# A change to a kernel

A Trainium2 kernel in raw Bass. Each change is traced through the code before it is run; then its result is given, and at the end why.

## The inputs

From the reference program:

~~~python
D_MODEL = 1024
BATCH = 1
SEQ = 1024
DEPTH = 4
N_MIXERS = 3
D_PLE = 256
RMS_EPS = 1e-6
LN_EPS = 1e-5
NEG_INF = -1e30
GDN_HEAD_DIM = 128
GDN_HEADS = D_MODEL // GDN_HEAD_DIM
GDN_WIDTH = GDN_HEADS * GDN_HEAD_DIM
GDN_CONV = 4
GDN_CHUNK = 64
GDN_IN = 4 * GDN_WIDTH + 2 * GDN_HEADS
CC_WIDTH = D_MODEL
CC_CONV = 31
CC_IN = 3 * CC_WIDTH
SWA_HEAD_DIM = 64
SWA_Q_HEADS = D_MODEL // SWA_HEAD_DIM
SWA_KV_HEADS = SWA_Q_HEADS // 8
SWA_GROUP = SWA_Q_HEADS // SWA_KV_HEADS
SWA_WIDTH = SWA_Q_HEADS * SWA_HEAD_DIM
SWA_KV_WIDTH = SWA_KV_HEADS * SWA_HEAD_DIM
SWA_WINDOW = 128
SWA_BLOCK = 128
SWA_IN = 2 * SWA_WIDTH + 2 * SWA_KV_WIDTH
REL_BUCKETS = 32
REL_MAX_DIST = 128
N_GDN_LAYERS = (DEPTH + 2) // 3
N_CC_LAYERS = (DEPTH + 1) // 3
N_SWA_LAYERS = DEPTH // 3
kernel_name = 'hybrid_gdn_conformer_swa_trunk'
~~~

The reference program's inputs, by name, type and shape:

~~~text
x: float32 [1, 1024, 1024]
p: float32 [4, 1, 1024, 256]
norm_g: float32 [4, 1024]
ple_w_gate: float32 [4, 1024, 1024]
ple_w_proj: float32 [4, 256, 1024]
rel_bias: float32 [32, 16]
gdn_w_in: float32 [2, 1024, 4112]
gdn_conv_w: float32 [2, 4, 3072]
gdn_A_log: float32 [2, 8]
gdn_dt_bias: float32 [2, 8]
gdn_norm_g: float32 [2, 128]
gdn_w_out: float32 [2, 1024, 1024]
cc_w_in: float32 [1, 1024, 3072]
cc_dw_w: float32 [1, 31, 1024]
cc_dw_b: float32 [1, 1024]
cc_ln_g: float32 [1, 1024]
cc_ln_b: float32 [1, 1024]
cc_w_out: float32 [1, 1024, 1024]
swa_w_in: float32 [1, 1024, 2304]
swa_q_norm_g: float32 [1, 64]
swa_k_norm_g: float32 [1, 64]
swa_sinks: float32 [1, 16]
swa_w_out: float32 [1, 1024, 1024]
~~~

## The kernel

This version passes the check below. Parts that the changes do not touch are left out, as marked.

~~~python
from contextlib import ExitStack
import numpy as np
import concourse.bass as bass
from concourse import mybir
F32 = mybir.dt.float32
F32R = mybir.dt.float32r
BF16 = mybir.dt.bfloat16
ALU = mybir.AluOpType
ACT = mybir.ActivationFunctionType
AX_X = mybir.AxisListType.X
P = 128
D = 1024
T = 1024
KT = D // P
HALF = 512
DEPTH = 4
# ... lines 17 to 19 left out
HEADS = 8
TAPS = 4
CHUNK = 128
NCHUNK = T // CHUNK
GROUP = 4
Z_EARLY = 32
LEVELS = 7
# ... lines 27 to 31 left out
HD = 64
# ... lines 33 to 38 left out
OUT = KT
# ... lines 40 to 44 left out
        self.eng, self.sem, self.base, self.n = eng, sem, base, 0
# ... lines 46 to 51 left out
def build(nc, d):
    ctx = ExitStack()
    with ctx:
        psum = [ctx.enter_context(nc.psum_tensor(f"bank{b}", [P, HALF], F32)) for b in range(8)]
        PB = [psum[0:2], psum[2:4]]
        DB = psum[4:8]
        def at(name, offset, shape, dt=F32):
            return nc.alloc_sbuf_tensor_at(name, [P] + shape, dt, offset=offset)
        S0 = 16512
        w_raw = [at(f"w_raw{j}", S0 + 4096 * j, [KT, P]) for j in range(2)]
        w_hi = [at(f"w_hi{j}", S0 + 8192 + 4096 * j, [KT, P], F32R) for j in range(2)]
        w_lo = [at(f"w_lo{j}", S0 + 16384 + 4096 * j, [KT, P], F32R) for j in range(2)]
        A0 = S0 + 24576
        a_hi = at("a_hi", A0, [KT, T], F32R)
        a_lo = at("a_lo", A0 + 32768, [KT, T], F32R)
        X0 = A0 + 65536
        x_sb = at("x_sb", X0, [KT, T])
        B0 = X0 + 32768
        b_hi = at("b_hi", B0, [KT, T], F32R)
        b_lo = at("b_lo", B0 + 32768, [KT, T], F32R)
        M0 = B0 + 65536
        C0 = 229344 - 11872
        cur = [C0]
        def const(name, shape, dt=F32):
            n = int(np.prod(shape)) * (2 if dt == BF16 else 4)
            t = at(name, cur[0], shape, dt)
            cur[0] += (n + 31) // 32 * 32
            assert cur[0] <= 229344, (name, cur[0])
            return t
        ident = const("ident", [P])
        ident_r = const("ident_r", [P], F32R)
        cum_u = const("cum_u", [P])
        mask_t = const("mask_t", [P])
        ones = const("ones", [P])
        level_mask = const("level_mask", [LEVELS, P], BF16)
        strict = const("strict", [P], BF16)
        norm_g = const("norm_g", [DEPTH, KT])
# ... lines 89 to 93 left out
        KINDS = 7
        NGC, EG, NEG_EG, EDEC, EGL, BETA, GG = range(KINDS)
        tok = const("tok", [HEADS, KINDS, NCHUNK])
        hv = [const(f"hv{j}", [KINDS, NCHUNK]) for j in range(2)]
# ... lines 98 to 103 stand in the diff
        mhalf_e = const("mhalf_e", [NCHUNK])
        tq = const("tq", [NCHUNK])
        oss = const("oss", [NCHUNK])
# ... lines 107 to 114 left out
        eps = const("eps", [1])
# ... lines 116 to 123 stand in the diff
                self.pw_raw = at(name + "pw_raw", base + 8192, [KT, PLE_K, P])
# ... lines 125 to 130 left out
        in_a, in_b = (a_hi, a_lo), (b_hi, b_lo)
        emb_a, emb_b = Embedding("a_", A0), Embedding("b_", B0)
        PLACES = {"gdn": (in_b, in_a, emb_b), "swa": (in_b, in_a, emb_b), "cc": (in_a, in_b, emb_a)}
# ... lines 134 to 136 left out
        uc = at("uc", B0, [KT, T])
        cc_gate = at("cc_gate", B0 + 32768, [KT, T])
        shared = [at(f"shared{j}", B0 + 49152 + 4096 * j, [T]) for j in range(2)]
# ... lines 140 to 146 stand in the diff
        q_n = [at(f"q_n{j}", X0 + 16384 + 4096 * j, [T]) for j in range(2)]
# ... lines 148 to 159 left out
        vb = [at(f"vb{j}", B0 + 16384 * j + 8192, [T]) for j in range(2)]
        zb = [at(f"zb{j}", B0 + 16384 * j + 12288, [T]) for j in range(2)]
# ... lines 162 to 170 stand in the diff
        dt_m = [slot("dt_m", g, 2) for g in range(2)]
        m_m = [slot("m_m", g, 2, F32R) for g in range(2)]
# ... lines 173 to 178 stand in the diff
        r_v = [slot("r_v", g, 7) for g in range(2)]
# ... lines 180 to 184 left out
        sq_o = at("sq_o", G0 + 3 * 2048, [P])
# ... lines 186 to 197 left out
        flat = lambda t: t[:, :, :].rearrange("p a b -> p (a b)")
        conv_flat = conv_w[:, :, :, :, :].rearrange("p s h r t -> p (s h r t)")
        tok_flat = tok[:, :, :, :].rearrange("p h k c -> p (h k c)")
        CONSTS = {
            "c_ident": ident[:, :], "c_cum_u": cum_u[:, :], "c_mask_t": mask_t[:, :], "c_ones": ones[:, :],
            "c_masks": mask_stage[:, :, :].rearrange("p a b -> p (a b)"),
            "c_norm_g": norm_g[:, :, :].rearrange("p a b -> p (a b)"), "c_conv_w": conv_flat,
            "c_a_log": a_log[:, :, :, :].rearrange("p s h c -> p (s h c)"),
            "c_dt_b": dt_b[:, :, :, :].rearrange("p s h c -> p (s h c)"),
# ... lines 207 to 211 left out
        def sem(name):
            return ctx.enter_context(nc.semaphore(name))
        const_loaded = sem("const_loaded")
# ... lines 215 to 217 left out
        w_split = sem("w_split")
        tile_done = sem("tile_done")
        pb_free = [sem(f"pb_free{j}") for j in range(2)]
        x_tile_loaded = [sem(f"x_tile_loaded{k}") for k in range(KT)]
        sq_done = sem("sq_done")
        acc_done = sem("acc_done")
        stat_done = sem("stat_done")
        rstd_step = sem("rstd_step")
        hf_done = sem("hf_done")
        split_hi = sem("split_hi")
        split_lo = sem("split_lo")
# ... lines 229 to 231 left out
        x_stored = sem("x_stored")
# ... lines 233 to 239 left out
        def split_at(l, which, k):
            return 24 * l + 8 * which + k
# ... lines 242 to 256 left out
        tok_done = sem("tok_done")
# ... lines 258 to 266 left out
        sqrt_done = sem("sqrt_done")
# ... lines 268 to 273 stand in the diff
        dts_ready = sem("dts_ready")
        gram_done = sem("gram_done")
        nt_ready = sem("nt_ready")
        ntr_ready = sem("ntr_ready")
# ... lines 278 to 284 left out
        m_done = sem("m_done")
# ... lines 286 to 291 stand in the diff
        ks_done = sem("ks_done")
# ... lines 293 to 300 left out
        o_ready = sem("o_ready")
        oss_ready = sem("oss_ready")
# ... lines 303 to 307 left out
        o_written = sem("o_written")
# ... lines 309 to 316 left out
        mu_ready = sem("mu_ready")
# ... lines 318 to 323 stand in the diff
        gated_u = sem("gated_u")
# ... lines 325 to 354 left out
        def gdn_slot(l):
            return l // 3
        @block.sync
        def _(sp):
            def section(source, base, n):
                first = 0
                if base == 0:
                    for j in range(2):
                        sp.dma_start(flat(w_raw[j]), source[j]).then_inc(w_loaded[j], 16)
                    first = 1
                with sp.Fori(first, n // 2) as i:
                    for j in range(2):
# ... lines 367 to 372 stand in the diff
                section(d["w_" + mixer + "_out"][gdn_slot(l) if mixer == "gdn" else 0], TILE0[l] + LAYER_IN[l], OUT)
                section(d["w_gate"][l], TILE0[l] + LAYER_IN[l] + OUT, OUT)
        @block.gpsimd
        def _(pool):
# ... lines 377 to 449 left out
            def cc(l):
                pair0 = TILE0[l] // 2
                for n in range(LAYER_IN[l] // 2):
                    for j in range(2):
                        split_tile(pair0 + n + 1, j)
                    if n < KT:
                        for i in range(1, CC_SHARED):
                            pool.wait_ge(cc_product, CC_SHARED * n + i + 1)
                            if n or i > 1:
# ... lines 459 to 464 stand in the diff
                    nc.gpsimd.tensor_tensor(uc[:, k, :], uc[:, k, :], cc_gate[:, k, :], ALU.mult)\
# ... lines 466 to 479 left out
        def _(pe):
            PASSES = ((0, 0), (0, 1), (1, 0))
            def product(out, j, k, half, act, last):
                for n, (wl, al) in enumerate(PASSES):
                    mm = pe.matmul(out[:, :], (w_lo if wl else w_hi)[j][:, k, :],
# ... lines 485 to 490 stand in the diff
                    pe.wait_ge(pb_free[j], pair)
                for k in range(KT):
                    if lo_waits is not None:
                        pe.wait_ge(split_lo, lo_waits + k + 1)
                    for half in range(2):
                        mm = product(PB[j][half], j, k, half, act, k == KT - 1)
                mm.then_inc(tile_done, 1)
            def stats(value, weights):
                pe.wait_ge(acc_done, 7 * value)
                for half in range(2):
                    mm = pe.matmul(DB[half][:, :], weights[:, :], acc[:, half * HALF:(half + 1) * HALF],
                                   start=True, stop=True)
# ... lines 503 to 510 stand in the diff
            def embedding_product(l, n, j):
                em = PLACES[MIXER[l]][2]
                if not isinstance(n, int) or n >= 2:
                    pe.wait_ge(p_t_done, OUT * l + n - 1)
# ... lines 515 to 523 left out
            def embedding(l):
# ... lines 525 to 531 left out
# ... lines 532 to 538 stand in the diff
                        for m, (wl, al) in enumerate(PASSES):
                            mm = pe.matmul(DB[half][0:2 * HEADS, :], (wb_lo if wl else wb_hi)[:, k, :],
                                           (a_lo if al else a_hi)[:, k, half * HALF:(half + 1) * HALF],
# ... lines 542 to 548 stand in the diff
                                      ident[0:2 * HEADS, 0:2 * HEADS])
                mm.then_inc(ba_done, 1)
# ... lines 551 to 557 left out
                    def fill(n):
                        for _ in range(n):
                            s = sent[0]
                            if s == end:
                                return
                            r, half, k, m = s // 48, s % 48 // 24, s % 24 // 3, s % 3
                            j, pair = (r + 1) % 2, pair0 + 2 * h + 1 + r // 2 + r % 2
                            if s % 48 == 0:
                                pe.wait_ge(w_split, 2 * pair + j + 1)
                                pe.wait_ge(pb_free[j], pair)
                            wl, al = PASSES[m]
                            mm = pe.matmul(PB[j][half][:, :], (w_lo if wl else w_hi)[j][:, k, :],
                                           (a_lo if al else a_hi)[:, k, half * HALF:(half + 1) * HALF],
                                           start=(k == 0 and m == 0), stop=(k == KT - 1 and m == 2),
                                           skip_group_check=True)
                            if s % 48 == 47:
                                mm.then_inc(tile_done, 1)
                            sent[0] += 1
                    return fill
                def prepare(h, fill):
# ... lines 578 to 586 stand in the diff
                    pe.transpose(out, kq[p][:, n, 0, :], ident[:, :]).then_inc(kt_done, 1)
                def delta(h, j, last):
# ... lines 589 to 610 left out
                    for lv in range(LEVELS):
# ... lines 612 to 623 left out
                        for g in range(2):
# ... lines 625 to 638 left out
                            for c in range(GROUP):
                                mm = pe.matmul(DB[2 * g + 1][:, c * P:(c + 1) * P], p_m[g][:, c, :],
# ... lines 641 to 652 stand in the diff
                        pe.wait_ge(y_ready, 2 * hh + g + 1)
# ... lines 654 to 660 stand in the diff
                        g, c, e = n // GROUP, n % GROUP, NCHUNK * hh + n
                        if n == 0:
                            pe.wait_ge(tt_ready, 2 * hh + 2)
# ... lines 664 to 711 left out
            def cc(l):
                pair0 = TILE0[l] // 2
                def mean(n):
                    pe.wait_ge(cc_done, n + 1)
                    for half in range(2):
# ... lines 717 to 741 stand in the diff
# ... lines 742 to 746 left out
                def heads(n, j, kv, last):
                    sent = [0]
                    def fill(count):
                        if last:
                            return
                        for _ in range(count):
                            s = sent[0]
                            if s == 96:
                                return
                            r, half, k, m = s // 48, s % 48 // 24, s % 24 // 3, s % 3
                            if s % 48 == 0:
                                pe.wait_ge(w_split, 2 * (pair0 + n + 2) + r + 1)
                                pe.wait_ge(pb_free[r], pair0 + n + 2)
                                if r == 0:
                                    pe.wait_ge(nln_done, 2 * n + 4)
                            wl, al = PASSES[m]
                            mm = pe.matmul(PB[r][half][:, :], (w_lo if wl else w_hi)[r][:, k, :],
                                           (a_lo if al else a_hi)[:, k, half * HALF:(half + 1) * HALF],
                                           start=(k == 0 and m == 0), stop=(k == KT - 1 and m == 2),
                                           skip_group_check=True)
                            if s % 48 == 47:
                                mm.then_inc(tile_done, 1)
                            sent[0] += 1
# ... lines 770 to 802 left out
                    for b in range(NB + 3):
# ... lines 804 to 812 left out
                        if not last and b == NB - 1:
# ... lines 814 to 823 stand in the diff
                for half in range(2):
                    mean_square(1, half, DB)
                pe.wait_ge(pb_free[1], pair0 + 1)
# ... lines 827 to 851 left out
        def _(act):
            def halves(t, off=0):
# ... lines 854 to 861 stand in the diff
                if l == 0:
# ... lines 863 to 871 stand in the diff
                    nc.scalar.activation(halves(sqt)[half], DB[half][:, :], ACT.Ln,
                                         scale=1.0 / D, bias=eps[:, 0:1]).then_inc(rstd_step, 1)
                act.wait_ge(rstd_step, 3 * l + 2)
# ... lines 875 to 886 stand in the diff
                    act.dma_start(flat(x_sb), d["x_t"] if l == 0 else d["x_save"][l - 1]).then_inc(x_reloaded, 16)
# ... lines 888 to 893 left out
            def embedding(l):
# ... lines 895 to 917 left out
                if l + 1 < LAYERS:
# ... lines 919 to 924 stand in the diff
                to = d["out"] if l + 1 == LAYERS else d["x_save"][l]
                act.dma_start(to[:, n * T:(n + 1) * T], x_sb[:, n, :]).then_inc(x_stored, 16)
            def gdn(l):
# ... lines 928 to 967 left out
                def decay(h, j):
                    for g in range(2):
                        act.wait_ge(arg_ready, 2 * (h0 + h) + g + 1)
                        for c in range(GROUP):
                            n = GROUP * g + c
# ... lines 973 to 978 stand in the diff
                    for g in range(2):
                        act.wait_ge(nt_ready, 2 * hh + g + 1)
                        copy_hi(flat(nt_r[g]), flat(nt[g])).then_inc(ntr_ready, 1)
# ... lines 982 to 1000 left out
                    for n in range(NCHUNK):
# ... lines 1002 to 1012 left out
                        if not last:
                            if n == 2:
                                tanh(h + 1, 1)
# ... lines 1016 to 1029 stand in the diff
                evacuate(0, 0)
# ... lines 1031 to 1066 left out
            def cc(l):
# ... lines 1068 to 1090 left out
                def gate(n):
# ... lines 1092 to 1094 left out
                                                   ACT.Silu)
# ... lines 1096 to 1104 stand in the diff
                for half in range(2):
# ... lines 1106 to 1109 left out
                    gate(n)
# ... lines 1111 to 1117 stand in the diff
                act.wait_ge(cc_rstd_step, 2)
                nc.scalar.activation(cc_rstd[:, :], cc_sq[:, :], ACT.Exp, scale=-0.5).then_inc(cc_rstd_step, 1)
# ... lines 1120 to 1129 left out
            def swa(l):
# ... lines 1131 to 1175 left out
                def heads(n, j, last):
# ... lines 1177 to 1190 left out
                    if not last:
# ... lines 1192 to 1197 stand in the diff
                act.wait_ge(tile_done, base + 2)
# ... lines 1199 to 1222 left out
                heads(KT - 2, 0, False)
# ... lines 1224 to 1236 stand in the diff
                    gdn(l)
# ... lines 1238 to 1244 left out
        def _(dve):
# ... lines 1246 to 1252 left out
            nc.vector.tensor_copy(level_mask[:, :, :], mask_stage[:, 0:LEVELS, :])
# ... lines 1254 to 1259 stand in the diff
                    return
# ... lines 1261 to 1281 stand in the diff
                if MIXER[l] == "gdn":
                    for k in range(KT):
                        dve.wait_ge(split_hi, split_at(l, 1, k) + 1)
# ... lines 1285 to 1328 left out
            def gdn(l):
# ... lines 1330 to 1365 left out
                        .then_inc(conv_done if q == TAPS - 1 else conv_step, 1)
# ... lines 1367 to 1379 stand in the diff
                                            mask_t[:, :].unsqueeze(1).to_broadcast([P, GROUP, P]), ALU.add)\
# ... lines 1381 to 1390 left out
                def delta(h, j, last):
# ... lines 1392 to 1416 left out
                    for lv in range(LEVELS):
# ... lines 1418 to 1423 left out
                                                    ALU.mult).then_inc(p_ready, 1)
# ... lines 1425 to 1430 stand in the diff
# ... lines 1431 to 1433 left out
                        for g in range(2):
# ... lines 1435 to 1440 left out
                            else:
                                dve.wait_ge(m_done, e + 1)
                                nc.vector.tensor_tensor(flat(m_m[g]), flat(m_m[g]).bitcast(F32), DB[2 * g][:, :],
                                                        ALU.add).then_inc(m_ready, 1)
                    conv_next((1, 0), (1, 1))
# ... lines 1446 to 1457 stand in the diff
                        dve.wait_ge(ks_done, e + 1)
                        nc.vector.scalar_tensor_tensor(r4[:, :], DB[0][:, 0:P], v[:, NEG_EG, n:n + 1], r_v[g][:, c, :],
# ... lines 1460 to 1466 stand in the diff
                            nc.vector.scalar_tensor_tensor(state[:, :], state[:, :], v[:, EGL, n:n + 1], DB[3][:, 0:P],
                                                           ALU.mult, ALU.add).then_inc(s_ready, 1)
                        dve.wait_ge(op_done, e + 1)
                        nc.vector.tensor_tensor(o_g[g][:, c, :], DB[1][:, 0:P], qs_sb[:, :], ALU.add)\
# ... lines 1471 to 1478 stand in the diff
                    if not last:
# ... lines 1480 to 1522 left out
# ... lines 1523 to 1533 stand in the diff
                delta(HEADS - 2, 0, False)
# ... lines 1535 to 1587 left out
            def swa(l):
# ... lines 1589 to 1636 left out
                def heads(n, j, last):
# ... lines 1638 to 1649 left out
# ... lines 1650 to 1655 stand in the diff
# ... lines 1656 to 1687 left out
def _arrays(a):
# ... lines 1689 to 1709 left out
    out = {
# ... lines 1711 to 1727 left out
        "c_gdn_g": a["gdn_norm_g"].T,
    }
    return {k: np.ascontiguousarray(v) for k, v in out.items()}
LAYERS = DEPTH
MIXER = ["gdn", "cc", "swa", "gdn"]
SPILL = [False, True, True, False]
STREAM = TILE0[LAYERS]
# ... lines 1735 to 1753 left out
~~~

## The check

Each version is built for the chip and then run in the instruction-level simulator with its race detector on. The run must end, and the outputs must be finite and agree with the reference within bounds. A version can fail by a data race, a semaphore race, a deadlock, NaN or inf, wrong values, a read of memory that it has not written, or a refusal by the build. The simulator fills memory that was never written with NaN and refuses most reads of bytes that still belong to an earlier tile. The race detector takes semaphore waits and drains, with what follows from them, as order. Queue order serves between TensorE's matmuls and transposes, except in the row-tile case below; on another engine it does not order a compute instruction's write after an earlier compute instruction's read, whatever the distance. It also counts as data races, when nothing orders them, two engines on one PSUM bank and 32-partition quadrant, reads included; two matmuls from different row tiles of one tiling mode into one bank and quadrant; and two Pool instructions in which different Q7 cores both read or both write the same 16 partitions, the cores being counted from each operand's start partition. A wait on an engine's compute instruction covers its earlier compute instructions. Most reads of SBUF or PSUM bytes last written under another tensor's name are refused, padding included.

## Change 1, to the kernel above

~~~diff
--- before.py
+++ after.py
@@ -98,6 +98,9 @@
         cw = const("cw", [3, TAPS])
         ssk = const("ssk", [NCHUNK])
         ssq = const("ssq", [NCHUNK])
+        gg_hi = const("gg_hi", [NCHUNK], F32R)
+        gg_lo = const("gg_lo", [NCHUNK])
+        ones_r = const("ones_r", [P], F32R)
         c_tok = const("c_tok", [NCHUNK])
         sq_tk = const("sq_tk", [NCHUNK])
         half_e = const("half_e", [NCHUNK])
@@ -116,8 +119,9 @@
         ln_eps = const("ln_eps", [1])
         acc = at("acc", M0, [T])
         sqt = at("sqt", M0 + 4096, [T])
+        sqt2 = at("sqt2", M0 + 8192, [T])
         rstd = at("rstd", B0 + 16384, [T])
-        hf = [at(f"hf{j}", B0 + 20480 + 4096 * j, [T]) for j in range(2)]
+        hf = [at(f"hf{j}", B0 + 20480 + 4096 * j, [T]) for j in range(KT)]
         class Embedding:
             def __init__(self, name, base):
                 self.p_raw = at(name + "p_raw", base, [PLE_K, T])
@@ -140,7 +144,8 @@
         scaled_tap = [at(f"scaled_tap{j}", B0 + 57344 + 4096 * j, [T]) for j in range(2)]
         mu = at("mu", M0, [T])
         cc_sq = at("cc_sq", M0 + 4096, [T])
-        cc_rstd = at("cc_rstd", M0 + 8192, [T])
+        sq_sum = at("sq_sum", M0 + 8192, [T])
+        cc_rstd = at("cc_rstd", M0, [T])
         bias = at("bias", X0, [2, 2, 2 * WINDOW])
         k_pad = [at("k_pad0", B0 + 6 * 4096, [2, T]), at("k_pad1", X0 + 4096, [2, T])]
         v_tok = at("v_tok", X0 + 12288, [NB, P])
@@ -162,9 +167,10 @@
         G0 = B0 + 32768
         def slot(name, g, s, dt=F32):
             return at(f"{name}{g}", G0 + (g * 8 + s) * 2048, [GROUP, P], dt)
-        u_g = [slot("u_g", g, 0) for g in range(2)]
+        u_hi = [slot("u_hi", g, 0, F32R) for g in range(2)]
+        u_lo = [slot("u_lo", 1, 2 + g, F32R) for g in range(2)]
         p_m = [slot("p_m", g, 0, F32R) for g in range(2)]
-        y_m = [slot("y_m", g, 0) for g in range(2)]
+        y_m = [slot("y_m", g, 0, F32R) for g in range(2)]
         arg = [slot("arg", g, 1) for g in range(2)]
         nt_r = [slot("nt_r", g, 1, F32R) for g in range(2)]
         tt = [slot("tt", g, 1) for g in range(2)]
@@ -173,6 +179,7 @@
         dts = [slot("dts", g, 3) for g in range(2)]
         mt_m = [slot("mt_m", g, 3, F32R) for g in range(2)]
         nt = [slot("nt", g, 4) for g in range(2)]
+        nt_lo = [slot("nt_lo", g, 4, F32R) for g in range(2)]
         o_g = [slot("o_g", g, 4) for g in range(2)]
         p_t_m = [slot("p_t_m", g, 5) for g in range(2)]
         k_dec = [slot("k_dec", g, 6) for g in range(2)]
@@ -268,6 +275,7 @@
         hv_ready = sem("hv_ready")
         c_ready = sem("c_ready")
         ug_ready = sem("ug_ready")
+        gg_step = sem("gg_step")
         rowg_done = sem("rowg_done")
         arg_ready = sem("arg_ready")
         dt_ready = sem("dt_ready")
@@ -286,6 +294,7 @@
         m_ready = sem("m_ready")
         mt_ready = sem("mt_ready")
         y_done = sem("y_done")
+        ntlo_ready = sem("ntlo_ready")
         y_ready = sem("y_ready")
         t_done = sem("t_done")
         tt_ready = sem("tt_ready")
@@ -318,6 +327,7 @@
         centred = sem("centred")
         cc_sq_ready = sem("cc_sq_ready")
         var_done = sem("var_done")
+        sq_added = sem("sq_added")
         cc_rstd_step = sem("cc_rstd_step")
         scaled_u = sem("scaled_u")
         silu_u = sem("silu_u")
@@ -367,6 +377,8 @@
                         sp.wait_ge(w_split, base + 2 * i + j - 1)
                         sp.dma_start(flat(w_raw[j]), source[bass.ds(2 * i + j, 1)]
                                      .rearrange("a p n -> (a p) n")).then_inc(w_loaded[j], 16)
+            for name, t in CONSTS.items():
+                sp.dma_start(t, d[name]).then_inc(const_loaded, 16)
             for l in range(LAYERS):
                 mixer = MIXER[l]
                 section(d["w_" + mixer + "_in"][gdn_slot(l) if mixer == "gdn" else 0], TILE0[l], LAYER_IN[l])
@@ -459,6 +471,11 @@
                                 pool.wait_ge(cc_added, (CC_SHARED - 1) * n + i - 1)
                             nc.gpsimd.tensor_tensor(shared[n % 2][:, :], shared[n % 2][:, :],
                                                     scaled_tap[i % 2][:, :], ALU.add).then_inc(cc_added, 1)
+                    for k in {KT + 1: (1,), KT + 2: (2, 3), KT + 3: range(4, KT)}.get(n, ()):
+                        pool.wait_ge(cc_sq_ready, k + 1)
+                        if k > 1:
+                            pool.wait_ge(sq_added, k - 1)
+                        nc.gpsimd.tensor_tensor(sq_sum[:, :], sq_sum[:, :], cc_sq[:, :], ALU.add).then_inc(sq_added, 1)
                 for k in range(KT):
                     pool.wait_ge(silu_u, k + 1)
                     pool.wait_ge(pb_free[k % 2], pair0 + KT + k // 2 + 1)
@@ -485,6 +502,27 @@
                                    act[al][:, k, half * HALF:(half + 1) * HALF],
                                    start=(k == 0 and n == 0), stop=(last and n == 2), skip_group_check=True)
                 return mm
+            def first_pair(pair, act, l, which):
+                for j in range(2):
+                    pe.wait_ge(w_split, 2 * pair + j + 1)
+                    if pair:
+                        pe.wait_ge(pb_free[j], pair)
+                for k in range(KT):
+                    pe.wait_ge(split_hi, split_at(l, which, k) + 1)
+                    for j in range(2):
+                        for half in range(2):
+                            for w in (w_hi, w_lo):
+                                pe.matmul(PB[j][half][:, :], w[j][:, k, :], act[0][:, k, half * HALF:(half + 1) * HALF],
+                                          start=(k == 0 and w is w_hi), stop=False, skip_group_check=True)
+                for j in range(2):
+                    for k in range(KT):
+                        if j == 0:
+                            pe.wait_ge(split_lo, split_at(l, which, k) + 1)
+                        for half in range(2):
+                            mm = pe.matmul(PB[j][half][:, :], w_hi[j][:, k, :],
+                                           act[1][:, k, half * HALF:(half + 1) * HALF],
+                                           start=False, stop=(k == KT - 1), skip_group_check=True)
+                    mm.then_inc(tile_done, 1)
             def tile(pair, j, act, lo_waits=None):
                 pe.wait_ge(w_split, 2 * pair + j + 1)
                 if not (isinstance(pair, int) and pair == 0):
@@ -503,8 +541,7 @@
                 mm.then_inc(stat_done, 1)
             def out_projection(l):
                 pair0 = (TILE0[l] + LAYER_IN[l]) // 2
-                for j in range(2):
-                    tile(pair0, j, PLACES[MIXER[l]][0], split_at(l, 1, 0) if j == 0 else None)
+                first_pair(pair0, PLACES[MIXER[l]][0], l, 1)
                 with pe.Fori(1, OUT // 2) as i:
                     for j in range(2):
                         tile(pair0 + i, j, PLACES[MIXER[l]][0])
@@ -532,7 +569,7 @@
                 embedding_product(l, OUT - 1, (OUT - 1) % 2)
             def gdn(l):
                 pair0, h0 = TILE0[l] // 2, HEADS * gdn_slot(l)
-                tile(pair0, 0, (a_hi, a_lo), split_at(l, 0, 0))
+                first_pair(pair0, (a_hi, a_lo), l, 0)
                 pe.wait_ge(wb_split, gdn_slot(l) + 1)
                 for half in range(2):
                     for k in range(KT):
@@ -542,7 +579,6 @@
                                            start=(k == 0 and m == 0), stop=(k == KT - 1 and m == 2),
                                            skip_group_check=True)
                 mm.then_inc(ba_rows_done, 1)
-                tile(pair0, 1, (a_hi, a_lo))
                 pe.wait_ge(ba_rows_ready, gdn_slot(l) + 1)
                 for c in range(NCHUNK):
                     mm = pe.transpose(DB[2][:, c * 16:c * 16 + 16], ba_rows[:, c * CHUNK:(c + 1) * CHUNK],
@@ -578,9 +614,11 @@
                     hh = h0 + h
                     for g in range(2):
                         pe.wait_ge(ug_ready, 2 * hh + g + 1)
-                        pe.matmul(DB[g][:, :], ones[:, :], flat(u_g[g]), start=True, stop=True)\
-                            .then_inc(rowg_done, 1)
-                    fill(10)
+                        for part in (u_hi, u_lo):
+                            mm = pe.matmul(DB[g][:, :], ones_r[:, :], flat(part[g]), start=(part is u_hi),
+                                           stop=(part is u_lo), skip_group_check=True)
+                        mm.then_inc(rowg_done, 1)
+                    fill(12)
                 def turn_k(h, p, n, out):
                     if n == 0:
                         pe.wait_ge(silu_done, 4 * (h0 + h) + 1)
@@ -641,12 +679,17 @@
                                                mt_m[g][:, c, :] if lv else ident_r[:, :],
                                                start=False, stop=(c == GROUP - 1), skip_group_check=True)
                             mm.then_inc(m_done, 1)
-                            fill(3)
+                            fill(3 if lv < LEVELS - 2 else 2)
                     for g in range(2):
                         pe.wait_ge(m_ready, 2 * (LEVELS * hh + LEVELS - 1) + g + 1)
+                        pe.wait_ge(ntlo_ready, 2 * hh + g + 1)
+                        pe.matmul(DB[2 * g][:, :], ident_r[:, :], flat(m_m[g]), start=True, stop=False,
+                                  skip_group_check=True)
                         for c in range(GROUP):
-                            mm = pe.matmul(DB[2 * g][:, c * P:(c + 1) * P], nt[g][:, c, :],
-                                           m_m[g][:, c, :].bitcast(F32), start=True, stop=True)
+                            for part in (nt_r, nt_lo):
+                                mm = pe.matmul(DB[2 * g][:, c * P:(c + 1) * P], part[g][:, c, :], m_m[g][:, c, :],
+                                               start=False, stop=(c == GROUP - 1 and part is nt_lo),
+                                               skip_group_check=True)
                         mm.then_inc(y_done, 1)
                         fill(3)
                     for g in range(2):
@@ -654,7 +697,7 @@
                         pe.wait_ge(mt_ready, 2 * (LEVELS * hh + LEVELS - 1) + g + 1)
                         for c in range(GROUP):
                             mm = pe.matmul(DB[2 * g + 1][:, c * P:(c + 1) * P], y_m[g][:, c, :],
-                                           mt_m[g][:, c, :].bitcast(F32), start=True, stop=True)
+                                           mt_m[g][:, c, :], start=True, stop=True)
                         mm.then_inc(t_done, 1)
                         fill(3)
                     for n in range(NCHUNK):
@@ -717,25 +760,25 @@
                         mm = pe.matmul(DB[half][:, :], ones[:, :], uc[:, n, half * HALF:(half + 1) * HALF],
                                        start=(n == 0), stop=(n == KT - 1), skip_group_check=True)
                     mm.then_inc(mean_done, 1)
-                def variance(n):
-                    pe.wait_ge(cc_sq_ready, n + 1)
+                def variance():
+                    pe.wait_ge(sq_added, KT - 1)
                     for half in range(2):
-                        mm = pe.matmul(DB[2 + half][:, :], ones[:, :], cc_sq[:, half * HALF:(half + 1) * HALF],
-                                       start=(n == 0), stop=(n == KT - 1), skip_group_check=True)
+                        mm = pe.matmul(DB[2 + half][:, :], ones[:, :], sq_sum[:, half * HALF:(half + 1) * HALF],
+                                       start=True, stop=True)
                     mm.then_inc(var_done, 1)
                 for n in range(KT):
-                    for j in range(2):
-                        tile(pair0 + n, j, in_a, split_at(l, 0, 0) if n + j == 0 else None)
+                    if n == 0:
+                        first_pair(pair0, in_a, l, 0)
+                    else:
+                        for j in range(2):
+                            tile(pair0 + n, j, in_a)
                     if n > 1:
                         mean(n - 2)
                 for n in range(KT):
                     tile(pair0 + KT + n // 2, n % 2, in_a)
                     if n in (1, 2):
                         mean(KT - 3 + n)
-                    if n > 3:
-                        variance(n - 4)
-                for n in range(KT - 4, KT):
-                    variance(n)
+                variance()
             def swa(l):
                 pair0 = TILE0[l] // 2
                 def mean_square(e, half, banks):
@@ -814,10 +857,12 @@
                             for half in range(2):
                                 mean_square(n + 2, half, PB[0])
                     fill(96)
-                pe.wait_ge(split_lo, split_at(l, 0, KT))
                 for n in range(2):
-                    for j in range(2):
-                        tile(pair0 + n, j, in_a)
+                    if n == 0:
+                        first_pair(pair0, in_a, l, 0)
+                    else:
+                        for j in range(2):
+                            tile(pair0 + n, j, in_a)
                     if n == 0:
                         for half in range(2):
                             mean_square(0, half, DB)
@@ -854,8 +899,6 @@
                 return [t[:, off + half * HALF:off + (half + 1) * HALF] for half in range(2)]
             def copy_hi(dst, src):
                 return nc.scalar.copy(dst, src)
-            for name, t in CONSTS.items():
-                act.dma_start(t, d[name]).then_inc(const_loaded, 16)
             for k in range(KT):
                 act.dma_start(x_sb[:, k, :], d["x_t"][:, k * T:(k + 1) * T]).then_inc(x_tile_loaded[k], 16)
             def squares(l, k):
@@ -863,9 +906,9 @@
                     act.wait_ge(x_tile_loaded[k], 16)
                 else:
                     act.wait_ge(x_new, OUT * (l - 1) + k + 1)
-                if k > 1:
-                    act.wait_ge(acc_done, 7 * l + k - 1)
-                nc.scalar.activation((sqt if k else acc)[:, :], x_sb[:, k, :], ACT.Square).then_inc(sq_done, 1)
+                if k > 2:
+                    act.wait_ge(acc_done, 7 * l + k - 2)
+                nc.scalar.activation(((sqt2, sqt)[k % 2] if k else acc)[:, :], x_sb[:, k, :], ACT.Square).then_inc(sq_done, 1)
             def norm(l):
                 act.wait_ge(stat_done, l + 1)
                 for half in range(2):
@@ -875,12 +918,11 @@
                 nc.scalar.activation(rstd[:, :], sqt[:, :], ACT.Exp, scale=-0.5).then_inc(rstd_step, 1)
                 for k in range(KT):
                     act.wait_ge(hf_done, KT * l + k + 1)
-                    copy_hi(a_hi[:, k, :], hf[k % 2][:, :]).then_inc(split_hi, 1)
+                    copy_hi(a_hi[:, k, :], hf[k][:, :]).then_inc(split_hi, 1)
             def out_projection(l):
                 if MIXER[l] == "gdn":
                     for k in range(KT):
-                        if k == 0:
-                            act.wait_ge(o_written, 2 * HEADS * (gdn_slot(l) + 1))
+                        act.wait_ge(o_written, 2 * HEADS * (gdn_slot(l) + 1))
                         copy_hi(b_hi[:, k, :], o_sb[:, k, :]).then_inc(split_hi, 1)
                 if MIXER[l] != "cc":
                     act.wait_ge(split_lo, split_at(l, 1, KT))
@@ -919,6 +961,7 @@
                     squares(l + 1, OUT - 1)
                 if SPILL[l] or l + 1 == LAYERS:
                     store(l, OUT - 1)
+                if l + 1 == LAYERS:
                     act.wait_ge(x_stored, 16 * OUT * (1 + sum(SPILL[:l])))
             def store(l, n):
                 act.wait_ge(x_new, OUT * l + n + 1)
@@ -973,6 +1016,12 @@
                             ins = nc.scalar.activation(dt_m[g][:, c, :], arg[g][:, c, :], ACT.Exp,
                                                        bias=hv[j][:, NGC, n:n + 1])
                         ins.then_inc(dt_ready, 1)
+                def output_square(hh, n):
+                    e = NCHUNK * hh + n
+                    act.wait_ge(o_ready, e + 1)
+                    nc.scalar.activation(sq_o[:, :], o_g[n // GROUP][:, n % GROUP, :], ACT.Square,
+                                         accum_out=oss[:, n:n + 1]).then_inc(oss_ready, 1)
+                    act.wait_ge(oss_ready, e + 1)
                 def delta(h, j, last):
                     hh = h0 + h
                     v = hv[j]
@@ -1016,14 +1065,9 @@
                             if n == 5:
                                 evacuate(h + 1, 2)
                             k_chunk(h + 1, 1 - j, n, DB[2][:, P:2 * P], 1)
-                        if n % GROUP == GROUP - 1:
-                            g = n // GROUP
-                            act.wait_ge(o_ready, e + 1)
-                            for c in range(GROUP):
-                                nc.scalar.activation(sq_o[:, :], o_g[g][:, c, :], ACT.Square,
-                                                     accum_out=oss[:, GROUP * g + c:GROUP * g + c + 1])\
-                                    .then_inc(oss_ready, 1)
-                                act.wait_ge(oss_ready, NCHUNK * hh + GROUP * g + c + 1)
+                        if n:
+                            output_square(hh, n - 1)
+                    output_square(hh, NCHUNK - 1)
                     if not last:
                         decay(h + 1, 1 - j)
                         tanh(h + 1, 2)
@@ -1096,9 +1140,10 @@
                     ins.then_inc(pb_free[n % 2], 1)
                 def square(n):
                     act.wait_ge(centred, n + 1)
-                    if n:
-                        act.wait_ge(var_done, n)
-                    nc.scalar.activation(cc_sq[:, :], uc[:, n, :], ACT.Square).then_inc(cc_sq_ready, 1)
+                    if n > 1:
+                        act.wait_ge(sq_added, n - 1)
+                    nc.scalar.activation((cc_sq if n else sq_sum)[:, :], uc[:, n, :], ACT.Square)\
+                        .then_inc(cc_sq_ready, 1)
                 for n in range(3):
                     gate(n)
                 act.wait_ge(mean_done, KT)
@@ -1111,7 +1156,7 @@
                 square(KT - 3)
                 square(KT - 2)
                 square(KT - 1)
-                act.wait_ge(var_done, KT)
+                act.wait_ge(var_done, 1)
                 for half in range(2):
                     nc.scalar.activation(halves(cc_sq)[half], DB[2 + half][:, :], ACT.Ln, scale=1.0 / D,
                                          bias=ln_eps[:, 0:1]).then_inc(cc_rstd_step, 1)
@@ -1192,6 +1237,7 @@
                         gate_tanh(n + 1, base + 2 * (n + 2) + 1, 1 - j)
                 act.wait_ge(bias_spread, 16)
                 act.wait_ge(split_lo, split_at(l, 0, KT))
+                act.wait_ge(x_stored, 16 * OUT * sum(SPILL[:l]))
                 load_bias(0, 0)
                 load_bias(1, 1)
                 raw_and_square(0, base, q_n[1])
@@ -1224,13 +1270,13 @@
                 heads(KT - 1, 1, True)
             def bias_window(n):
                 return d["bias_window"][:, bass.ds(2 * n, 2), :]
+            for k in range(KT):
+                squares(0, k)
             act.wait_ge(bias_sum, 1)
             act.dma_start(d["bias_rows"], bias_rows[:, :]).then_inc(bias_stored, 16)
             act.wait_ge(bias_stored, 16)
             act.dma_start(d["bias_copies"], d["bias_rows"].unsqueeze(1).to_broadcast([QH, P, BIAS_LEN]))\
                 .then_inc(bias_spread, 16)
-            for k in range(KT):
-                squares(0, k)
             for l in range(LAYERS):
                 norm(l)
                 if MIXER[l] == "gdn":
@@ -1254,6 +1300,7 @@
             nc.vector.tensor_copy(strict[:, :], mask_stage[:, LEVELS, :])
             nc.vector.tensor_scalar(cc_w[:, :, :], cc_w[:, :, :], 0.5, None, ALU.mult)
             nc.vector.tensor_scalar(gdn_gh[:, :, :], gdn_g[:, :, :], 0.5, None, ALU.mult)
+            nc.vector.tensor_copy(ones_r[:, :], ones[:, :])
             nc.vector.tensor_copy(ident_r[:, :], ident[:, :]).then_inc(const_ready, 1)
             def accumulate(l, k):
                 if k == 0:
@@ -1261,21 +1308,16 @@
                 dve.wait_ge(sq_done, KT * l + k + 1)
                 if k > 1:
                     dve.wait_ge(acc_done, 7 * l + k - 1)
-                nc.vector.tensor_tensor(acc[:, :], acc[:, :], sqt[:, :], ALU.add).then_inc(acc_done, 1)
+                nc.vector.tensor_tensor(acc[:, :], acc[:, :], (sqt2, sqt)[k % 2][:, :], ALU.add).then_inc(acc_done, 1)
             def norm(l):
-                def scaled(k):
-                    if k > 1:
-                        dve.wait_ge(split_lo, split_at(l, 0, k - 1))
-                    nc.vector.scalar_tensor_tensor(hf[k % 2][:, :], x_sb[:, k, :], norm_g[:, l, k:k + 1],
+                dve.wait_ge(rstd_step, 3 * (l + 1))
+                for k in range(KT):
+                    nc.vector.scalar_tensor_tensor(hf[k][:, :], x_sb[:, k, :], norm_g[:, l, k:k + 1],
                                                    rstd[:, :], ALU.mult, ALU.mult).then_inc(hf_done, 1)
-                dve.wait_ge(rstd_step, 3 * (l + 1))
-                scaled(0)
                 for k in range(KT):
-                    if k + 1 < KT:
-                        scaled(k + 1)
                     dve.wait_ge(hf_done, KT * l + k + 1)
                     dve.wait_ge(split_hi, split_at(l, 0, k) + 1)
-                    nc.vector.tensor_tensor(a_lo[:, k, :], hf[k % 2][:, :], a_hi[:, k, :].bitcast(F32),
+                    nc.vector.tensor_tensor(a_lo[:, k, :], hf[k][:, :], a_hi[:, k, :].bitcast(F32),
                                             ALU.subtract).then_inc(split_lo, 1)
             def out_projection(l):
                 pair0 = (TILE0[l] + LAYER_IN[l]) // 2
@@ -1367,13 +1409,21 @@
                 def token_values(h, p):
                     nc.vector.tensor_copy(flat(hv[p]), tok_flat[:, bass.ds(h * KINDS * NCHUNK, KINDS * NCHUNK)])\
                         .then_inc(hv_ready, 1)
-                def log_decays(h, p):
-                    hh, v = h0 + h, hv[p]
+                def log_decays(h, p, groups):
+                    hh = h0 + h
                     dve.wait_ge(hv_ready, hh + 1)
-                    for g in range(2):
-                        nc.vector.tensor_tensor(u_g[g][:, :, :], cum_u[:, :].unsqueeze(1).to_broadcast([P, GROUP, P]),
-                                                v[:, GG, GROUP * g:GROUP * g + GROUP].unsqueeze(2)
-                                                .to_broadcast([P, GROUP, P]), ALU.mult).then_inc(ug_ready, 1)
+                    if 0 in groups:
+                        nc.vector.tensor_copy(gg_hi[:, :], hv[p][:, GG, :]).then_inc(gg_step, 1)
+                        dve.wait_ge(gg_step, 2 * hh + 1)
+                        nc.vector.tensor_tensor(gg_lo[:, :], hv[p][:, GG, :], gg_hi[:, :].bitcast(F32), ALU.subtract)\
+                            .then_inc(gg_step, 1)
+                    dve.wait_ge(gg_step, 2 * hh + 2)
+                    for g in groups:
+                        for part, gg in ((u_hi, gg_hi[:, :].bitcast(F32)), (u_lo, gg_lo[:, :])):
+                            ins = nc.vector.tensor_tensor(
+                                part[g][:, :, :], cum_u[:, :].unsqueeze(1).to_broadcast([P, GROUP, P]),
+                                gg[:, GROUP * g:GROUP * g + GROUP].unsqueeze(2).to_broadcast([P, GROUP, P]), ALU.mult)
+                        ins.then_inc(ug_ready, 1)
                 def rows(h, g):
                     dve.wait_ge(rowg_done, 2 * (h0 + h) + g + 1)
                     nc.vector.tensor_tensor(arg[g][:, :, :], DB[g][:, :].rearrange("p (c i) -> p c i", c=GROUP),
@@ -1425,6 +1475,10 @@
                         conv_next(*fillers)
                         if lv == 1:
                             conv(h, 3, 4, j)
+                            for g in range(2):
+                                dve.wait_ge(ntr_ready, 2 * hh + g + 1)
+                                nc.vector.tensor_tensor(flat(nt_lo[g]), flat(nt[g]), flat(nt_r[g]).bitcast(F32),
+                                                        ALU.subtract).then_inc(ntlo_ready, 1)
                             dve.wait_ge(ssq_done, NCHUNK * (hh + 1))
                             nc.vector.tensor_scalar(tq[:, :], ssq[:, :], RMS_EPS * CHUNK, 4 * RMS_EPS * RMS_EPS * CHUNK,
                                                     ALU.mult, ALU.add).then_inc(tq_ready, 1)
@@ -1446,12 +1500,14 @@
                     for g in range(2):
                         dve.wait_ge(m_ready, 2 * (LEVELS * hh + LEVELS - 1) + g + 1)
                         dve.wait_ge(y_done, 2 * hh + g + 1)
-                        nc.vector.scalar_tensor_tensor(flat(y_m[g]), DB[2 * g][:, :], -1.0, flat(m_m[g]).bitcast(F32),
-                                                       ALU.mult, ALU.subtract).then_inc(y_ready, 1)
+                        nc.vector.scalar_tensor_tensor(
+                            y_m[g][:, :, :], DB[2 * g][:, :].rearrange("p (c i) -> p c i", c=GROUP), -1.0,
+                            ident[:, :].unsqueeze(1).to_broadcast([P, GROUP, P]), ALU.mult, ALU.add)\
+                            .then_inc(y_ready, 1)
                     for g in range(2):
                         dve.wait_ge(t_done, 2 * hh + g + 1)
-                        nc.vector.scalar_tensor_tensor(flat(tt[g]), flat(mt_m[g]).bitcast(F32), 2.0, DB[2 * g + 1][:, :],
-                                                       ALU.mult, ALU.add).then_inc(tt_ready, 1)
+                        nc.vector.tensor_tensor(flat(tt[g]), flat(mt_m[g]).bitcast(F32), DB[2 * g + 1][:, :],
+                                                ALU.add).then_inc(tt_ready, 1)
                     nc.vector.memset(state[:, :], 0.0).then_inc(s_ready, 1)
                     for n in range(NCHUNK):
                         g, c, e = n // GROUP, n % GROUP, NCHUNK * hh + n
@@ -1460,7 +1516,9 @@
                                                        ALU.mult, ALU.add).then_inc(r4_ready, 1)
                         conv_next(*{0: [(1, 2)], 1: [(1, 3)], 3: [(1, 4)], 6: [(2, 0)], 7: [(2, 1)]}.get(n, []))
                         if n == 2 and not last:
-                            log_decays(h + 1, nj)
+                            log_decays(h + 1, nj, (0,))
+                        if n == 4 and not last:
+                            log_decays(h + 1, nj, (1,))
                         if n < NCHUNK - 1:
                             dve.wait_ge(ds_done, (NCHUNK - 1) * hh + n + 1)
                             dve.wait_ge(s_ready, e + 1)
@@ -1471,8 +1529,8 @@
                             .then_inc(o_ready, 1)
                         if n == 7 and not last:
                             rows(h + 1, 0)
-                        if n == 4 or n == 7:
-                            m = slice(4 * (n // 4 if n == 7 else 0), 4 * (n // 4 if n == 7 else 0) + 4)
+                        if n == 5 or n == 7:
+                            m = slice(0, GROUP) if n == 5 else slice(GROUP, NCHUNK)
                             dve.wait_ge(oss_ready, NCHUNK * hh + m.stop)
                             nc.vector.scalar_tensor_tensor(om[:, m], oss[:, m], 1.0 / P, tq[:, m], ALU.mult,
                                                            ALU.add).then_inc(om_ready, 1)
@@ -1523,11 +1581,13 @@
                 ch.end(5)
                 dve.wait_ge(tok_done, s + 1)
                 token_values(0, 0)
-                log_decays(0, 0)
+                log_decays(0, 0, (0, 1))
                 rows(0, 0)
                 rows(0, 1)
                 norms(0, 0)
                 conv(0, 2, 4, 0)
+                if any(SPILL[:l]):
+                    dve.wait_ge(x_stored, 16 * OUT * sum(SPILL[:l]))
                 with dve.Fori(0, (HEADS - 2) // 2) as i:
                     for j in range(2):
                         delta(2 * i + j, j, False)
@@ -1650,6 +1710,7 @@
                     if not last:
                         gate(n + 1, 1 - j)
                 dve.wait_ge(split_lo, split_at(l, 0, KT))
+                dve.wait_ge(x_stored, 16 * OUT * sum(SPILL[:l]))
                 for kv in range(2):
                     for hh in range(2):
                         ins = nc.vector.memset(k_pad[kv][HD * (1 - hh):HD * (1 - hh) + HD, hh, :], 0.0)
~~~

### Trace

1. The hunks, in order.
 - New constants `gg_hi`, `gg_lo`, `ones_r`: 32 + 32 + 512 bytes.
 - New `sqt2` at M0+8192. `hf` grows from 2 to 8 tiles at B0+20480.
 - `sq_sum` takes M0+8192, and `cc_rstd` moves to M0.
 - `u_g` becomes `u_hi` in slot (g,0) and `u_lo` in slot (1,2+g). `y_m` becomes F32R. `nt_lo` aliases `nt` in slot 4.
 - New semaphores `gg_step`, `ntlo_ready`, `sq_added`.
 - The constant DMAs move from act to sp.
 - Pool sums the cc squares; PE `variance` becomes one product.
 - `first_pair` serves all three mixers and the out projection.
 - PE: row sums, y and t go to F32R; `fill` counts change.
 - Act: squares alternate buffers, output squares run one chunk late, `x_stored` waits move, squares(0) precede the bias store.
 - DVE: norm in two sweeps, split log decays, `nt_lo`, new y and tt formulas, om at n==5.

2. Space. S0=16512, A0=41088, X0=106624, B0=139392, M0=204928, C0=217472. `sqt2` and `sq_sum` end at M0+12288=217216, below C0. `hf[7]` ends at B0+53248, inside the 65536 of B. The constants grow by 576 bytes under an assert, but several of their lines are left out, so that total cannot be formed.

3. Squares. `(sqt2, sqt)[k % 2]`: k=1 uses sqt, k=2 sqt2, k=3 sqt. The k=3 write waits acc_done ≥ 7l+1, the add that read sqt for k=1. k=7 waits 7l+5, the add of k=5. Act k=1 and k=2 in the next layer come after `x_new`, which lies behind the old norm. Producer and consumer pick the same buffer.

4. Does the wider `hf` hit live bytes? Its writes follow `rstd_step` 3(l+1), which follows every square and so every `x_new` of the previous layer; that layer's embedding products are then consumed. The readers are the act copy and the DVE subtract; `first_pair` waits split_lo for all k before its first tile_done. In swa the explicit split_lo waits stand before `load_bias` and the k_pad memset. The two DVE sweeps need no slot waits, since each k has its own tile. Staging tensors at left-out addresses cannot be checked.

5. `first_pair`. For k=0, `start` is set only with w_hi, in each of four separate banks. The w_lo and later passes add, and w_hi×a_lo closes at k=7. That is the same three products as PASSES, 48 per tile. tile_done rises for j=0, then j=1. It waits split_hi at 24l+8·which+k+1, the numbering DVE already uses. Both pb_free[j] ≥ pair concern the preceding pair, which the previous section evacuates without this one. In gdn the ba rows now come after both tiles, and nothing printed needs them earlier.

6. cc squares: can pool and act block each other? LAYER_IN/2 = 12, so n runs 0..11. At n=9 pool first splits pair 10, then waits cc_sq_ready ≥ 2. Square 0 needs only the mean, whose last product follows PE tile n=2 of pair 9, split at n=8; square 1 also stands behind gate 3, whose tile n=3 is of pair 9 too. Pair 10's split needs tiles 2 and 3, freed by gates 0 and 1. At n=10 pair 11 needs tiles 4 and 5, freed by gates 2 and 3; then k=2 waits cc_sq_ready 3, from square(2), which waits sq_added 1. At n=11 tiles 6 and 7 need gates 4 and 5, then k=4..7 alternate with act one by one. The gate/square interleave is partly left out, but no gate printed waits on a later add. The chain advances.

7. cc buffers. square(0) writes sq_sum; square(1) writes cc_sq. Pool k=1 waits 2, covering both. square(2) waits sq_added 1, after pool read cc_sq. PE waits sq_added 7; var_done 1 precedes Ln, which overwrites cc_sq. `cc_rstd` over mu is written after act has waited `centred` for all eight tiles. A sum of squares then a ones product gives the same variance.

8. u tiles. `u_lo[0]` is the m_m[1] slot and `u_lo[1]` the mt_m[1] slot. At n==2 DVE has passed y_done and t_done, so PE has finished with m_m and y_m. mt_m[1] was also read by DVE for tt; PE waits tt_ready 2hh+2 at n=0, and DVE's wait on ds_done from that chunk covers this read before n==4. Next, dt_m[1] reuses slot (1,2): decay g=1 waits arg_ready, which follows rowg_done of both groups. `gg_step` values are 2hh+1 and 2hh+2, from DVE only. An earlier head's gg reads are covered by rowg_done, waited in rows.

9. Does PE need ug g=1 before DVE's n==4? The row products fill DB[0] and DB[1], which ks and op still use through n=7, and `rows(h+1, 0)` sits at n==7. The exact call line is left out; this placement makes n==4 early enough.

10. The inverse step. `nt_lo` overwrites nt after ntr_ready, so act's copy has read it; y waits ntlo_ready. nt_r in slot 1 survives until tt, written after t_done, later than y. The identity product opens bank DB[2g] and the eight products add to it, giving M+NM. y = I−(M+NM), and tt = Mᵀ + yᵀMᵀ = 2Mᵀ−(M+NM)ᵀMᵀ, equal to the old form. Each DVE operation has one PSUM input. y is a small residual, so its F32R rounding matters little.

11. Output squares. Act at n squares chunk n−1 after its o_ready. DVE at n==5 waits oss_ready 4, from chunk 3, done in act's n=4 trip, needing o_ready of n=3. At n==7 the wait for 8 follows o_ready of chunk 7. sq_o lies on mt_m[0]; its first write follows o_ready, behind tt and t. No cycle appears.

12. x_stored. SPILL gives 128 at layer 2 and 256 at layer 3, both full totals of stores issued. Act waits before bias and q_n, DVE before k_pad. In gdn DVE waits before delta; writes into X ahead of it would race, but none is printed. The x_save reload in gdn follows o_written, behind that DVE wait. The final count 16·8·3 matches two spills plus out.

13. Fill counts: +2 in prepare, −1 per group in levels 5 and 6. The remaining fills in the chunk loop are left out, so a stall cannot be shown from them.

14. Forecast: no fault is established. The riskiest new access is `u_lo` over m_m[1] and mt_m[1], closed by `dve.wait_ge(t_done, 2 * hh + g + 1)` and the ds_done wait. What remains is unseen constant space and staging addresses; a pass is expected.

Verdict before the run: it passes the check (chance of passing: 68 in 100).

### Result

The version passed the check.

## Why change 1 passed

A near version failed with a data race:

~~~text
RaceCondition: Single-core race (core 0)
READ(hv0_74) without proper synchronization with prior op WRITE(hv0_74) which is DVE instruction #60, but this READ is only synchronized with DVE instructions through #59.
Prior Instruction I-8288 : DVE TensorCopy wait:S[tok_done]>=1 out=[dt.float32@hv0_74_set:[[56, 128], [1, 56]]] in=[dt.float32@tok_73_set:[[448, 128], [1, 56]]]  update:S[hv_ready]++1
Current Instruction I-8289 : DVE TensorCopy out=[dt.float32r@gg_hi_79_set:[[8, 128], [1, 8]]] in=[dt.float32@hv0_74_set+48:[[56, 128], [1, 8]]]  update:S[gg_step]++1
~~~

From that version to this one (the hunks that bear on the fault; 8 others are left out):

~~~diff
--- before.py
+++ after.py
@@ -1409,12 +1410,14 @@
                     nc.vector.tensor_copy(flat(hv[p]), tok_flat[:, bass.ds(h * KINDS * NCHUNK, KINDS * NCHUNK)])\
                         .then_inc(hv_ready, 1)
-                def log_decays(h, p):
+                def log_decays(h, p, groups):
                     hh = h0 + h
-                    nc.vector.tensor_copy(gg_hi[:, :], hv[p][:, GG, :]).then_inc(gg_step, 1)
-                    dve.wait_ge(gg_step, 2 * hh + 1)
-                    nc.vector.tensor_tensor(gg_lo[:, :], hv[p][:, GG, :], gg_hi[:, :].bitcast(F32), ALU.subtract)\
-                        .then_inc(gg_step, 1)
+                    dve.wait_ge(hv_ready, hh + 1)
+                    if 0 in groups:
+                        nc.vector.tensor_copy(gg_hi[:, :], hv[p][:, GG, :]).then_inc(gg_step, 1)
+                        dve.wait_ge(gg_step, 2 * hh + 1)
+                        nc.vector.tensor_tensor(gg_lo[:, :], hv[p][:, GG, :], gg_hi[:, :].bitcast(F32), ALU.subtract)\
+                            .then_inc(gg_step, 1)
                     dve.wait_ge(gg_step, 2 * hh + 2)
-                    for g in range(2):
+                    for g in groups:
                         for part, gg in ((u_hi, gg_hi[:, :].bitcast(F32)), (u_lo, gg_lo[:, :])):
                             ins = nc.vector.tensor_tensor(
@@ -1577,5 +1582,5 @@
                 dve.wait_ge(tok_done, s + 1)
                 token_values(0, 0)
-                log_decays(0, 0)
+                log_decays(0, 0, (0, 1))
                 rows(0, 0)
                 rows(0, 1)
~~~

The place where the near version failed is the start of `log_decays`. `token_values` writes `hv[p]` with a Vector copy, and `gg_hi` is then copied from `hv[p][:, GG, :]` on the same engine. In this version `dve.wait_ge(hv_ready, hh + 1)` stands before that read, and the copy into `hv` carries `.then_inc(hv_ready, 1)`.

The near version lacks that wait; its body opens with the `gg_hi` copy. Its message names the pair: I-8288 writes `hv0_74` and raises `hv_ready`, and I-8289 reads `hv0_74_set+48` with no wait printed. Offset 48 is `GG`, kind 6 times 8 chunks. At the head of the section the two calls, `token_values(0, 0)` and `log_decays(0, 0)`, are adjacent.

The deciding rule comes from the check's wording and the message: off TensorE, only semaphore waits and drains, with what follows from them, give order, so queue order on Vector does not serve. The Trainium skill's VectorE page agrees: its DRAIN does not make a same-engine read-after-write safe, and the tail of a tile just written was measured stale. These eight values are the last of 56. The kernel before the change had the same wait, in front of its `u_g` products.

The later waits on `gg_step` order `gg_hi` before `gg_lo` and both before the `u` products, and they stand after the read of `hv`, so they could not replace this one.

The trace in hindsight. The forecast was right, but no step named the deciding line. Step 8 checked the `u` tiles and `gg_step` ("from DVE only") and passed over `hv_ready`, the wait that the near version lacks. 

The result settles, for the simulator, the doubts that rested on left-out lines: the constant total and staging addresses (steps 2 and 4), the gate and square order (step 6), the place of the row-product call (step 9), the writes into X before the gdn wait (step 12) and the remaining fills (step 13). The near version on a chip is not run.

To carry over. When a change puts a new Vector read in front of existing work in a helper, check that a wait on the Vector write it reads or on a later Vector compute instruction, an explicit drain, or a wait on another engine's instruction that itself follows such a wait, stands before the new read, because queue order on that engine does not make a read-after-write safe.
